# A change to a kernel

A Trainium2 kernel in raw Bass. Each change is traced through the code before it is run; then its result is given, and at the end why.

## The inputs

From the reference program:

~~~python
D_MODEL = 1024
BATCH = 1
SEQ = 256
DEPTH = 1
HEAD_DIM = 64
A_HEADS = 8
B_HEADS = 8
N_SELF_HEADS = A_HEADS + B_HEADS
W_A = A_HEADS * HEAD_DIM
W_B = B_HEADS * HEAD_DIM
MOBA_BLOCK = 256
MOBA_TOPK = 3
MOBA_Q_CHUNK = 64
Q_BLOCK = 128
DSA_KV_RANK = 256
IDX_HEADS = 8
IDX_DIM = 32
DSA_TOPK = 256
REL_BUCKETS = 32
REL_MAX_DIST = 128
X_HEADS = 4
W_X = X_HEADS * HEAD_DIM
MEM_LEN = 256
N_GROUPS = 4
EXPERTS_PER_GROUP = 8
N_EXPERTS = N_GROUPS * EXPERTS_PER_GROUP
EXPERT_TOPK = 2
D_EXPERT = 512
MOE_BLOCK = 256
EPS = 1e-6
NEG = -1e30
OFF_AQ = 0
OFF_AK = OFF_AQ + W_A
OFF_AV = OFF_AK + W_A
OFF_BQ = OFF_AV + W_A
OFF_CKV = OFF_BQ + W_B
OFF_IQ = OFF_CKV + DSA_KV_RANK
OFF_IK = OFF_IQ + IDX_HEADS * IDX_DIM
OFF_IW = OFF_IK + IDX_DIM
OFF_GA = OFF_IW + IDX_HEADS
OFF_GB = OFF_GA + D_MODEL
IN_COLS = OFF_GB + D_MODEL
kernel_name = 'hybrid_moba_dsa_hmoe_block'
_drawn_inputs = setup_inputs
def setup_inputs(seed: int = 0) -> dict:
    key = jax.random.key(seed)
    ks = jax.random.split(key, 26)
    def nrm(k, shape, scale):
        return jax.random.normal(k, shape, jnp.float32) * scale
    def gain(k, shape):
        return 1.0 + 0.02 * jax.random.normal(k, shape, jnp.float32)
    L = DEPTH
    return {
        'x': nrm(ks[0], (BATCH, SEQ, D_MODEL), 1.0),
        'mem': nrm(ks[1], (BATCH, MEM_LEN, D_MODEL), 1.0),
        'rel_bias': nrm(ks[2], (REL_BUCKETS, N_SELF_HEADS), 0.5),
        'final_norm': gain(ks[3], (D_MODEL,)),
        'norm_mix': gain(ks[4], (L, D_MODEL)),
        'w_in': nrm(ks[5], (L, D_MODEL, IN_COLS), D_MODEL ** -0.5),
        'ckv_norm': gain(ks[6], (L, DSA_KV_RANK)),
        'w_uk': nrm(ks[7], (L, DSA_KV_RANK, W_B), DSA_KV_RANK ** -0.5),
        'w_uv': nrm(ks[8], (L, DSA_KV_RANK, W_B), DSA_KV_RANK ** -0.5),
        'w_oa': nrm(ks[9], (L, W_A, D_MODEL), W_A ** -0.5),
        'w_ob': nrm(ks[10], (L, W_B, D_MODEL), W_B ** -0.5),
        'w_out': nrm(ks[11], (L, D_MODEL, D_MODEL), D_MODEL ** -0.5),
        'norm_x': gain(ks[12], (L, D_MODEL)),
        'mem_norm': gain(ks[13], (L, D_MODEL)),
        'wq_x': nrm(ks[14], (L, D_MODEL, W_X), D_MODEL ** -0.5),
        'wk_x': nrm(ks[15], (L, D_MODEL, W_X), D_MODEL ** -0.5),
        'wv_x': nrm(ks[16], (L, D_MODEL, W_X), D_MODEL ** -0.5),
        'wo_x': nrm(ks[17], (L, W_X, D_MODEL), W_X ** -0.5),
        'norm_moe': gain(ks[18], (L, D_MODEL)),
        'w_group': nrm(ks[19], (L, D_MODEL, N_GROUPS), D_MODEL ** -0.5),
        'b_group': nrm(ks[20], (L, N_GROUPS), 0.01),
        'w_router': nrm(ks[21], (L, D_MODEL, N_EXPERTS), D_MODEL ** -0.5),
        'b_router': nrm(ks[22], (L, N_EXPERTS), 0.01),
        'w1': nrm(ks[23], (L, N_EXPERTS, D_MODEL, D_EXPERT), D_MODEL ** -0.5),
        'w3': nrm(ks[24], (L, N_EXPERTS, D_MODEL, D_EXPERT), D_MODEL ** -0.5),
        'w2': nrm(ks[25], (L, N_EXPERTS, D_EXPERT, D_MODEL), D_EXPERT ** -0.5),
    }
def setup_inputs(seed=0):
    import zlib
    import numpy as np
    out = dict(_drawn_inputs(seed))
    spreads = {}
    factors = {'final_norm': 9.034,
     'ckv_norm': 4.828,
     'norm_x': 4.887,
     'mem_norm': 4.769,
     'b_group': 33.496,
     'b_router': 43.473,
     'norm_moe': 8.0}
    for name, (base, spread) in spreads.items():
        noise = np.random.default_rng([zlib.crc32(name.encode()), seed]).standard_normal(out[name].shape)
        drawn = base * np.exp(spread * noise) if base else spread * noise
        out[name] = jnp.asarray(drawn.astype(out[name].dtype))
    for name, factor in factors.items():
        out[name] = (out[name] * factor).astype(out[name].dtype)
    return out
~~~

## The kernel

This version passes the check below. Parts that the changes do not touch are left out, as marked.

~~~python
import math
from contextlib import ExitStack
import numpy as np
import concourse.bass as bass
from concourse import mybir
ALU = mybir.AluOpType
ACT = mybir.ActivationFunctionType
AX_X = mybir.AxisListType.X
F32 = mybir.dt.float32
F32R = mybir.dt.float32r
I32 = mybir.dt.int32
P = 128
T, D = 256, 1024
TT = T // P
KD = D // P
HEADS, HD = 8, 64
W_HEADS = HEADS * HD
RANK = 256
IDX_HEADS, IDX_DIM = 8, 32
TOPK = min(256, T // 4)
BUCKETS, MAX_DIST = 32, 128
MEM, X_HEADS = 256, 4
W_X = X_HEADS * HD
GROUPS, PER_GROUP = 4, 8
EXPERTS = GROUPS * PER_GROUP
D_E = 512
FC = D_E // P
N_RT = GROUPS + EXPERTS
EPS = 1e-6
NEG = -1e30
TAKEN = -3e38
SCALE = HD ** -0.5
C_AQ, C_AK, C_AV, C_BQ = (i * W_HEADS for i in range(4))
C_CKV = 4 * W_HEADS
C_IQ = C_CKV + RANK
C_IK = C_IQ + IDX_HEADS * IDX_DIM
C_GA = C_IK + IDX_DIM + IDX_HEADS
C_GB = C_GA + D
SLOTS = 32
SHARE = P // SLOTS
STEPS = EXPERTS // SHARE
ROUNDS = T // SLOTS
RING = 3
MOE_SLOTS = [9, 6, 7, 1, 2, 3, 4, 5, 8, 0, 10]
MOE_RING = len(MOE_SLOTS)
AGAIN_RING = 8
SLOT = 4096
SLICE = SLOT // SHARE
MOE_CHUNKS = 12
UNROLL = 2
TURNS = STEPS // UNROLL
TURN_CHUNKS = UNROLL * MOE_CHUNKS
ALL_UNITS = STEPS * MOE_CHUNKS
K_ID, K_LT, K_ONE, K_CAUSAL = 0, P, 2 * P, 3 * P
K_SLOT = K_CAUSAL + 3 * P
K_N = K_SLOT + SLOTS
# ... lines 57 to 77 left out
JOBS = (["iq", "ikw", "ckv", "ckvT", "aq0", "aq1", "ak0", "ak1", "av0", "av1", "km", "vm"]
# ... lines 79 to 82 left out
CHUNKS = ["ckv_iq", "aq", "ak", "av", "kx_vx", "ga0", "ga1", "uk_uv", "bq", "gb0", "gb1",
          "oa", "ob", "out0", "out1", "qx_ox"]
LAST_JOB = {"ckv_iq": "ckv", "aq": "aq1", "ak": "ak1", "av": "av1", "kx_vx": "vm", "ga0": "ga1", "ga1": "ga3",
            "uk_uv": "vb1", "bq": "bq1", "gb0": "gb1", "gb1": "gb3", "oa": "oa3", "ob": "ob3", "out0": "out1",
            "out1": "out3", "qx_ox": "xo3"}
PARTS = {"uk_uv": 2, "kx_vx": 2, "qx_ox": 2}
assert (len(CHUNKS) - 1) % RING == MOE_SLOTS[-2]
SPLITS = (["iq", "ikw", "ckv", "aq0", "aq1", "ak0", "ak1", "av0", "av1", "km", "vm"] + [f"ga{i}" for i in range(4)]
          + ["bq0", "bq1", "gb0", "gb1", "gb2", "oa0", "gb3", "oa1", "oa2", "oa3"]
          + [f"ob{i}" for i in range(4)] + [f"out{i}" for i in range(4)] + ["qx"])
SLOT_JOBS = [[], ["km", "vm"], ["ga0", "ga1"], ["ga2", "ga3"], ["bq0", "bq1"], ["gb0", "gb1"], ["gb2", "oa0"],
             ["gb3", "oa1"], ["oa2", "oa3"]]
POOL_LOW = ()
IKW = 4 * IDX_DIM + IDX_HEADS
def low_parts(name):
    by_pool = name in POOL_LOW
    return by_pool, sum((n in POOL_LOW) == by_pool for n in SPLITS[:SPLITS.index(name) + 1])
def landed(name):
    c = CHUNKS.index(name)
    return c % RING, 16 * sum(PARTS.get(CHUNKS[i], 1) for i in range(c % RING, c + 1, RING))
def front_parts(s):
    return sum(PARTS.get(CHUNKS[i], 1) for i in range(s, len(CHUNKS), RING)) if s < RING else 0
def unit_landed(q):
    s = MOE_SLOTS[q % MOE_RING]
    return s, 16 * (front_parts(s) + q // MOE_RING + 1)
def again_landed(j):
    i = j % AGAIN_RING
    s = MOE_SLOTS[i]
    first_time = len(range(i, ALL_UNITS, MOE_RING))
    return s, 16 * (front_parts(s) + first_time + j // AGAIN_RING + 1)
def decoder_layer(nc, x, mem, rel_bias, final_norm, norm_mix, w_in, ckv_norm, w_uk, w_uv, w_oa, w_ob,
                  w_out, norm_x, mem_norm, wq_x, wk_x, wv_x, wo_x, norm_moe, w_group, b_group,
                  w_router, b_router, w1, w3, w2, consts, buckets, below, out):
    with ExitStack() as ctx:
        def sb(name, shape, dt=F32):
            return ctx.enter_context(nc.sbuf_tensor(name, shape, dt))
        def sem(name):
            return ctx.enter_context(nc.semaphore(name))
        slots_own = sb("slots_own", [P, RING, SLOT])
        with ExitStack() as early:
            def sb_early(name, shape):
                return early.enter_context(nc.sbuf_tensor(name, shape, F32R))
# ... lines 125 to 131 left out
        x_sb = sb("x_sb", [P, TT, D])
        xn = sb("xn", [P, TT, D])
        with ExitStack() as early:
            h_high, h_low = (early.enter_context(nc.sbuf_tensor(f"h_{p}", [P, KD, T], F32R)) for p in ("high", "low"))
# ... lines 136 to 152 left out
        memory_kv_data = sb("memory_kv_data", [P, D])
# ... lines 154 to 161 left out
        gain = sb("gain", [P, 5, KD])
# ... lines 163 to 168 left out
        rstd = sb("rstd", [P, 6, 2])
# ... lines 170 to 176 left out
        rs = sb("rs", [P, 4, TT])
        rl = sb("rl", [P, TT, GROUPS + EXPERTS])
        wanted = sb("wanted", [P, TT, 2, 8])
        most = sb("most", [P, 1])
        most_i = sb("most_i", [P, 1], I32)
        mem_sb = ga[:].rearrange("p a b -> p (a b)").rearrange("p (t d) -> p t d", t=TT)
        junk = gb
        relu = xn
        relu4 = relu[:].rearrange("p a b -> p (a b)")[:, 0:4 * 3 * P].rearrange("p (h c) -> p h c", h=4)
        bias_rows = probT[0:2 * HEADS, 0, 0, :]
        one_hot = probT[0:BUCKETS, 1, 0, :]
        below_sb = probT[0:2 * HEADS, 1, 1, :]
        iwT = memory_kv_data[0:IDX_HEADS, 0:T]
        ckvT = iqT
        qxT = iqT
        unpicked = score
        oxT = ckvn
        def flat(buf):
            return buf.rearrange("p a b -> p (a b)")
        xprob = flat(ga[:]).rearrange("p (h t m) -> p h t m", h=X_HEADS, t=TT)
        xprobT = flat(gb[:]).rearrange("p (h m t) -> p h m t", h=X_HEADS, m=2)
        rt = flat(gb[:])[:, 0:14 * TT * EXPERTS].rearrange(
            "p (n t e) -> p n t e", n=14, t=TT)
        fgain = memory_kv_data[:]
        xT = ga
# ... lines 202 to 206 left out
        actT = flat(vb[:])[:, 0:D_E].rearrange("p (f s) -> p f s", f=FC)
        selwT = flat(vb[:])[:, D_E:D_E + T]
        sel = iqT[:, 0].rearrange("p (t e s) -> p t e s", t=TT, e=SHARE)
        selw = iqT[:, 1].rearrange("p (t e s) -> p t e s", t=TT, e=SHARE)
        ident = const[:, K_ID:K_ID + P]
        ps = ctx.enter_context(nc.psum_tensor("ps", [P, 8, 512], F32))
        turned = ps[:, 2:6, :].rearrange("p b (k t) -> p (b k) t", k=2)
        bias_dram = nc.dram_tensor("bias_rows_dram", [2 * HEADS, T + P], F32).ap()
        bias_rep = nc.dram_tensor("bias_rep_dram", [2 * HEADS, P, T + P], F32).ap()
        mem_in, ident_in, const_in, gain_in = sem("mem_in"), sem("ident_in"), sem("const_in"), sem("gain_in")
        iq_in = sem("iq_in")
        x_in = [sem(f"x_in{t}") for t in range(TT)]
        gain0_in = sem("gain0_in")
        small_in, tab_in, bias_out, bias_repeated, bias_in, fgain_in = (
            sem("small_in"), sem("tab_in"), sem("bias_out"), sem("bias_repeated"), sem("bias_in"), sem("fgain_in"))
        slot_in = [sem(f"slot_in{i}") for i in range(MOE_RING)]
        chunk_used = sem("chunk_used")
        half_set = sem("half_set")
        squares = [sem(f"squares{t}") for t in range(TT)]
        rstd_set = [sem(f"rstd_set{t}") for t in range(TT)]
        xn_set = [sem(f"xn_set{t}") for t in range(TT)]
        mem_scaled = [sem(f"mem_scaled{t}") for t in range(TT)]
        turn_done = sem("turn_done")
        h_high_set, h_low_set = sem("h_high_set"), sem("h_low_set")
        split_high = sem("split_high")
        low_set = (sem("low_set_v"), sem("low_set_p"))
        o_split, merge_added, merge_high = sem("o_split"), sem("merge_added"), sem("merge_high")
        biasrow_done, biasrow_set = sem("biasrow_done"), sem("biasrow_set")
# ... lines 235 to 270 left out
        def job(name):
            j = JOBS.index(name)
            return j % 2, j // 2 + 1
        def job_computed(eng, name):
            b, n = job(name)
            eng.wait_ge(proj_done[b], n)
            return ps[:, b, :]
        def job_evacuated(eng, name):
            b, n = job(name)
            eng.wait_ge(proj_free[b], n)
        def evacuates(ins, name):
            ins.then_inc(proj_free[job(name)[0]], 1)
        def chunk(name):
            return ring[CHUNKS.index(name) % RING]
        def w512(name):
            return chunk(name).rearrange("p (k n) -> p k n", k=KD)
        def halves(name):
            return chunk(name).rearrange("p (a k n) -> p a k n", a=2, k=KD)
        def weights(name):
            if name in ("iq", "ckv"):
                return "ckv_iq", halves("ckv_iq")[:, ("iq", "ckv").index(name)]
            if name in ("km", "vm"):
                return "kx_vx", halves("kx_vx")[:, ("km", "vm").index(name)]
            if name == "qx":
                return "qx_ox", halves("qx_ox")[:, 0]
            stem, i = name[:-1], int(name[-1])
            if stem in ("oa", "ob"):
                return stem, chunk(stem).rearrange("p (k n) -> p k n", k=4)[:, :, 256 * i:256 * i + 256]
            c = f"{stem}{i // 2}" if stem in ("ga", "gb", "out") else stem
            return c, w512(c)[:, :, 256 * (i % 2):256 * (i % 2) + 256]
        def part(buf, name):
            k, n = (KD, IKW) if name == "ikw" else weights(name)[1].shape[1:]
            return buf[:, SPLITS.index(name) % 2, 0:k * n].rearrange("p (k n) -> p k n", k=k)
        def pieces(name, buf):
            dst = part(buf, name)
            if name != "ikw":
                return [(weights(name)[1], dst)]
            keys = w_ikw[:, :, 0:IDX_DIM].unsqueeze(2).to_broadcast([P, KD, 4, IDX_DIM])
            return [(keys, dst[:, :, 0:4 * IDX_DIM].rearrange("p k (j d) -> p k j d", j=4)),
                    (w_ikw[:, :, IDX_DIM:], dst[:, :, 4 * IDX_DIM:])]
        def chunk_landed(eng, name):
            s, v = landed(name)
            eng.wait_ge(slot_in[s], v)
        def weights_landed(eng, name):
            if name == "ikw":
                eng.wait_ge(ikw_in, 16)
            elif name == "iq":
                eng.wait_ge(iq_in, 16)
            else:
                chunk_landed(eng, weights(name)[0])
        def weights_split(eng, name):
            by_pool, n = low_parts(name)
            eng.wait_ge(low_set[by_pool], n)
        def low_weights(eng, name):
            eng.wait_ge(split_high, SPLITS.index(name) + 1)
            for (src, low), (_, high) in zip(pieces(name, w_low), pieces(name, w_high)):
                m = eng.tensor_tensor(low, src, high.bitcast(F32), ALU.subtract)
            m.then_inc(low_set[low_parts(name)[0]], 1)
        w_in2, w_out2 = w_in[0], w_out[0]
        block = ctx.enter_context(nc.Block())
        @block.sync
        def _(sp):
            def cols(c0, n):
                return w_in2.rearrange("(p k) n -> p k n", k=KD)[:, :, c0:c0 + n]
            def chunk_done(name):
                if name in SPLITS:
                    weights_split(sp, SPLITS[SPLITS.index(name) - 1])
                    weights_split(sp, name)
                else:
                    job_computed(sp, name)
            def fill(name, parts):
                c = CHUNKS.index(name)
                if c >= RING:
                    chunk_done(LAST_JOB[CHUNKS[c - RING]])
                at = 0
                for src in parts:
                    n = src.shape[1] * src.shape[2]
                    dst = chunk(name)[:, at:at + n].rearrange("p (k n) -> p k n", n=src.shape[2])
                    sp.dma_start(dst, src).then_inc(slot_in[c % RING], 16)
                    at += n
            x_v = x[0].rearrange("(t p) d -> p t d", p=P)
            sp.dma_start(x_sb[:, 0, :], x_v[:, 0, :]).then_inc(x_in[0], 16)
            sp.dma_start(x_sb[:, 1, :], x_v[:, 1, :]).then_inc(x_in[1], 16)
            sp.dma_start(ident, consts[:, 0:P]).then_inc(ident_in, 16)
            sp.dma_start(gain[:, 0, :], norm_mix[0].rearrange("(p k) -> p k", k=KD)).then_inc(gain0_in, 16)
            sp.dma_start(halves("ckv_iq")[:, 0], cols(C_IQ, 256)).then_inc(iq_in, 16)
            sp.dma_start(w_ikw, cols(C_IK, IDX_DIM + IDX_HEADS)).then_inc(ikw_in, 16)
            sp.dma_start(rel_sb[:], rel_bias).then_inc(tab_in, 16)
            sp.dma_start(one_hot, buckets).then_inc(tab_in, 16)
            sp.dma_start(below_sb, below).then_inc(tab_in, 16)
            sp.dma_start(halves("ckv_iq")[:, 1], cols(C_CKV, 256)).then_inc(slot_in[0], 16)
            sp.dma_start(mem_sb, mem[0].rearrange("(t p) d -> p t d", p=P)).then_inc(mem_in, 16)
            sp.dma_start(const[:, P:], consts[:, P:]).then_inc(const_in, 16)
            sp.dma_start(gain_c[:], ckv_norm[0].rearrange("(p k) -> p k", k=2)).then_inc(gain_in, 16)
            with nc.allow_non_contiguous_dma(reason="gains of 1024 numbers, once"):
                sp.dma_start(gain[:, 1, :], mem_norm[0].rearrange("(k p) -> p k", p=P)).then_inc(gain_in, 16)
            fill("aq", [cols(C_AQ, 512)])
            fill("ak", [cols(C_AK, 512)])
            with nc.allow_non_contiguous_dma(reason="gains of 1024 numbers, once"):
                sp.dma_start(gain[:, 2, :], norm_x[0].rearrange("(k p) -> p k", p=P)).then_inc(small_in, 16)
                sp.dma_start(gain[:, 4, :], norm_moe[0].rearrange("(k p) -> p k", p=P)).then_inc(small_in, 16)
                sp.dma_start(w_rt[:, :, 0:GROUPS], w_group[0].rearrange("(k p) n -> p k n", k=KD)).then_inc(small_in, 16)
            sp.dma_start(w_rt[:, :, GROUPS:], w_router[0].rearrange("(k p) n -> p k n", k=KD)).then_inc(small_in, 16)
            sp.dma_start(gain[:, 3, :], norm_moe[0].rearrange("(p k) -> p k", k=KD)).then_inc(small_in, 16)
            sp.dma_start(b_rt[:, 0:GROUPS], b_group.to_broadcast([P, GROUPS])).then_inc(small_in, 16)
            sp.dma_start(b_rt[:, GROUPS:], b_router.to_broadcast([P, EXPERTS])).then_inc(small_in, 16)
# ... lines 377 to 400 left out
            def load_unit(matrix, expert, s, signal):
                src = expert_weights[matrix][:, bass.ds(expert, 1), :]
                sp.dma_start(ring[s].unsqueeze(1), src).then_inc(signal, 16)
            def load_slice(matrix, expert, i, n, s, signal):
                src = expert_weights[matrix][:, expert:expert + SHARE, i * n:(i + 1) * n]
                sp.dma_start(ring[s].rearrange("p (e n) -> p e n", e=SHARE), src).then_inc(signal, 16)
            def load(q):
                step, j = q // MOE_CHUNKS, q % MOE_CHUNKS
                s = MOE_SLOTS[q % MOE_RING]
                if step == 0 and j < 8:
                    load_slice(j % 2, 0, j // 2, SLICE, s, slot_in[s])
                elif step == STEPS - 1 and j >= 8:
                    load_slice(2, step * SHARE, j - 8, SLICE, s, slot_in[s])
                else:
                    load_unit(j // SHARE, step * SHARE + j % SHARE, s, slot_in[s])
# ... lines 416 to 434 left out
            def load_again(turn, expert):
                for j in range(TURN_CHUNKS):
                    sp.wait_ge(chunk_used, sp.snap(turn * TURN_CHUNKS + (ALL_UNITS + j - AGAIN_RING + 1)))
                    sp.sem_inc(chunk_asked, 1)
                    e = sp.snap(expert + (j // MOE_CHUNKS * SHARE + j % SHARE))
                    s, _ = again_landed(j)
                    load_unit(j % MOE_CHUNKS // SHARE, e, s, slot_in[s])
# ... lines 442 to 449 left out
            for t in range(TT):
                sp.wait_ge(out_set[t], 1)
                sp.dma_start(out_v[:, t, :], xn[:, t, :]).then_inc(out_written, 16)
            sp.wait_ge(out_written, 16 * TT)
        @block.tensor
        def _(pe):
            def turn(src, ready):
                for t in range(TT):
                    pe.wait_ge(ready[t], 1)
                    for b in range(4):
                        for k in range(2 * b, 2 * b + 2):
                            m = pe.transpose(turned[:, k, t * P:(t + 1) * P], src[:, t, k * P:(k + 1) * P], ident)
                        if t == TT - 1:
                            m.then_inc(turn_done, 1)
            def turn_residual(b):
                pe.wait_ge(resid_set, b + 1)
                for k in range(2 * b, 2 * b + 2):
                    for t in range(TT):
                        m = pe.transpose(turned[:, k, t * P:(t + 1) * P], x_sb[:, t, k * P:(k + 1) * P], ident)
                m.then_inc(turn_done, 1)
            h = (h_high, h_low)
            def h_ready(n):
                def ready(k):
                    if k % 2 == 0:
                        pe.wait_ge(h_low_set, 4 * n + k // 2 + 1)
                return ready
            def begin(name):
                b, n = job(name)
                if n > 1:
                    pe.wait_ge(proj_free[b], n - 1)
                return ps[:, b, :]
            def end(ins, name):
                ins.then_inc(proj_done[job(name)[0]], 1)
            def columns(name, w, src, blocks, width):
                o = begin(name)
                kk = w.shape[1]
                for i, c in enumerate(blocks):
                    for k in range(kk):
                        m = pe.matmul(o[:, i * width:(i + 1) * width], w[:, k, c * P:(c + 1) * P], src[:, k, :],
                                      start=(k == 0), stop=(k == kk - 1))
                end(m, name)
                return m
            def rows(name, w, src, tiles, c0, n):
                o = begin(name)
                kk = w.shape[1]
                for i, t in enumerate(tiles):
                    for k in range(kk):
                        m = pe.matmul(o[:, i * n:(i + 1) * n], src[:, k, t * P:(t + 1) * P], w[:, k, c0:c0 + n],
                                      start=(k == 0), stop=(k == kk - 1))
                end(m, name)
                return m
            def split_columns(name, src, ready=None):
                o = begin(name)
                weights_split(pe, name)
# ... lines 504 to 513 left out
                end(m, name)
            def split_rows(name, src, ready=None):
                o = begin(name)
                weights_split(pe, name)
                wh, wl = part(w_high, name), part(w_low, name)
                for t in range(TT):
                    for k in range(KD):
                        if ready and t == 0:
                            ready(k)
                        for j, (w, x_) in enumerate(((wh, src[0]), (wl, src[0]), (wh, src[1]))):
                            m = pe.matmul(o[:, t * 256:(t + 1) * 256], x_[:, k, t * P:(t + 1) * P], w[:, k, :],
                                          start=(k + j == 0), stop=(k == KD - 1 and j == 2))
                end(m, name)
            pe.wait_ge(ident_in, 16)
            turn(xn, xn_set)
            pe.wait_ge(tab_in, 48)
            m = pe.matmul(ps[0:2 * HEADS, 7, 0:3 * P], rel_sb[:], one_hot, start=True, stop=True)
            m.then_inc(biasrow_done, 1)
            o = begin("iq")
            wh, wl = part(w_high, "iq"), part(w_low, "iq")
            for j, (w, x_) in enumerate(((wh, h_high), (wl, h_high), (wh, h_low))):
                if j == 1:
                    weights_split(pe, "iq")
                for k in range(KD):
                    if k % 2 == 0 and j != 1:
                        pe.wait_ge((h_high_set, None, h_low_set)[j], k // 2 + 1)
                    for i in range(2):
                        m = pe.matmul(o[:, i * T:(i + 1) * T], w[:, k, i * P:i * P + P], x_[:, k, :],
# ... lines 542 to 554 left out
            def index_logits(b):
                for h in range(4):
                    q = 32 * h
                    pe.matmul(ps[:, 2 + h, 0:P], iqT[q:q + 32, b, 0:P], ikT[q:q + 32, 0:P], start=True, stop=True)
                    m = pe.matmul(ps[:, 2 + h, P:3 * P], iqT[q:q + 32, b, P:T], ikT[q:q + 32, :],
                                  start=True, stop=True)
                m.then_inc(idx_done, 1)
# ... lines 562 to 602 left out
            def turn_probs(n):
                pe.wait_ge(prob_set, n + 1)
                if n >= 1:
                    pe.wait_ge(o_split, n)
                for h in range(2):
                    if n >= 1:
                        pe.wait_ge((probT_copied_a, probT_copied_v)[h], n)
                    for c in range(3):
                        m = pe.transpose(ps[:, 6 + h, c * P:(c + 1) * P], logit[:, n % 2, h, c * P:(c + 1) * P], ident)
                    m.then_inc(probT_done, 1)
# ... lines 613 to 631 left out
            def latent():
                job_evacuated(pe, "ckvT")
                chunk_landed(pe, "uk_uv")
                w = chunk("uk_uv")[:, 0:2048].rearrange("p (a k n) -> p a k n", a=2, k=2)
                columns("kb0", w[:, 0], ckvT, (0, 1), T)
                columns("kb1", w[:, 0], ckvT, (2, 3), T)
                rows("vb0", w[:, 1], ckvT, (0,), 0, 512)
                rows("vb1", w[:, 1], ckvT, (1,), 0, 512)
# ... lines 640 to 658 left out
            def merged_ready(k):
                if k % 2 == 0:
                    pe.wait_ge(merged_set, k // 2 + 1)
# ... lines 662 to 697 left out
            def turn_for_router(i):
                pe.wait_ge(xresid_set, i + 1)
                for j in range(4):
                    k = 4 * (i % 2) + j
                    m = pe.transpose(ps[:, 2 + i, j * P:(j + 1) * P], x_sb[:, i // 2, k * P:(k + 1) * P], ident)
                m.then_inc(xturned, 1)
            def route(t):
                for k in range(KD):
                    if k % 4 == 0:
                        pe.wait_ge(xT_copied, 2 * t + k // 4 + 1)
                    m = pe.matmul(ps[0:N_RT, 6 + t, 0:P], w_rt[:, k, :], xT[:, k, t * P:(t + 1) * P],
                                  start=(k == 0), stop=(k == KD - 1))
                m.then_inc(logitsT_done, 1)
# ... lines 711 to 729 left out
            def start_sum(t):
                for c in range(2):
                    pe.matmul(ps[:, 2 * t + c, :], ident, x_sb[:, t, 512 * c:512 * c + 512],
                              start=True, stop=True, skip_group_check=True)
# ... lines 734 to 742 left out
            pe.matmul(ps[:, 6, 2 * EXPERTS:3 * EXPERTS], one, chosen[:, 1, :], start=False,
                      stop=True).then_inc(count_done, 1)
            start_sum(1)
            pe.wait_ge(count_read, 1)
            for t in range(TT):
                pe.wait_ge(xn_set[t], 2)
            def expert_step(it, unit, slices_in=False, slices_out=False):
                def up_matmul(matrix, k, e, w):
                    return pe.matmul(ps[SLOTS * e:SLOTS * e + SLOTS, 4 + matrix, :],
                                     xeT[:, k, SLOTS * e:SLOTS * e + SLOTS], w,
                                     start=(k == 0), stop=(k == KD - 1), skip_group_check=True)
                def down_matmul(c, f, e, w):
                    return pe.matmul(ps[SLOTS * e:SLOTS * e + SLOTS, 4 + c, :],
                                     actT[:, f, SLOTS * e:SLOTS * e + SLOTS], w,
                                     start=(f == 0), stop=(f == FC - 1), skip_group_check=True)
# ... lines 758 to 826 left out
                def unit(j):
                    s, value = unit_landed(it * MOE_CHUNKS + j)
                    pe.wait_ge(slot_in[s], value)
                    return ring[s]
# ... lines 831 to 834 left out
            with pe.If(fullest > SLOTS):
                with pe.Fori(1, ROUNDS) as r:
                    with pe.If(fullest > r * SLOTS):
                        with pe.Fori(0, TURNS) as g:
                            for u in range(UNROLL):
                                def unit_again(j):
                                    s, value = again_landed(u * MOE_CHUNKS + j)
                                    per_turn = 16 * (TURN_CHUNKS // AGAIN_RING)
                                    pe.wait_ge(slot_in[s], (g + (r - 1) * TURNS) * per_turn + value)
                                    return ring[s]
                                expert_step((g + r * TURNS) * UNROLL + u, unit_again)
            pe.matmul(ps[0:1, 6, 0:1], ident[:, 0:1], ident[:, 0:1], start=True, stop=True).then_inc(moe_done, 1)
        @block.scalar
        def _(act):
            def square(src, n, t, junk, signal):
                return act.activation(junk, src, ACT.Square, accum_out=ssq[:, n, t:t + 1]).then_inc(signal, 1)
            def scaled(src, n, t):
                return act.activation(xn[:, t, :].rearrange("p (k q) -> p k q", k=KD),
                                      src.rearrange("p (q k) -> p k q", k=KD), ACT.Copy, scale=rstd[:, n, t:t + 1])
            def split_turned(n, b, g, high):
                act.wait_ge(turn_done, 4 * n + b + 1)
                for k in range(2 * b, 2 * b + 2):
                    m = act.activation(high[:, k, :], turned[:, k, :], ACT.Copy, scale=gain[:, g, k:k + 1])
                m.then_inc(h_high_set, 1)
            def split_weights(u):
                name = SPLITS[u]
                weights_landed(act, name)
                if u >= 2:
                    job_computed(act, SPLITS[u - 2])
                for src, dst in pieces(name, w_high):
                    m = act.activation(dst, src, ACT.Copy)
                m.then_inc(split_high, 1)
            def after(name):
                u = SPLITS.index(name) + 2
                if u < len(SPLITS):
                    split_weights(u)
            def copy_job(name, dst, src=None):
                o = job_computed(act, name)
                evacuates(act.activation(dst, o if src is None else src(o), ACT.Copy), name)
            act.wait_ge(x_in[0], 16)
            square(x_sb[:, 0, :], 0, 0, xn[:, 0, :], squares[0])
            act.wait_ge(rstd_set[0], 1)
            scaled(x_sb[:, 0, :], 0, 0).then_inc(xn_set[0], 1)
            act.wait_ge(gain0_in, 16)
            split_weights(0)
            for b in range(4):
                split_turned(0, b, 0, h_high)
            split_weights(1)
            act.wait_ge(mem_in, 16)
            square(mem_sb[:, 0, :], 1, 0, junk[:, 0:4, :].rearrange("p a b -> p (a b)"), squares[0])
            copy_job("iq", iqT[:].rearrange("p a b -> p (a b)"))
            after("iq")
            after("ikw")
            act.wait_ge(idx_done, 1)
            act.activation(relu4, ps[:, 2:6, 0:3 * P], ACT.Relu).then_inc(relu_set, 1)
            act.wait_ge(rstd_set[0], 2)
            act.activation(mem_sb[:, 0, :], mem_sb[:, 0, :], ACT.Copy, scale=rstd[:, 1, 0:1]).then_inc(mem_scaled[0], 1)
            act.wait_ge(gain_in, 16 * 2)
            o = job_computed(act, "ckv")
# ... lines 894 to 911 left out
            def pair(buf, i):
                return buf[:, 2 * i:2 * i + 2, :].rearrange("p a b -> p (a b)")
            def by_rows(o):
                return o.rearrange("p (t n) -> p t n", t=TT)
# ... lines 916 to 922 left out
            def exps(n):
                act.wait_ge(max_set, n + 1)
                for h in range(2):
                    for t in range(TT):
                        seg = slice(0, P) if t == 0 else slice(P, 3 * P)
                        j = 2 * h + t
                        m = act.activation(logit[:, n % 2, h, seg], logit[:, n % 2, h, seg], ACT.Exp,
                                           bias=nmax[:, n, j:j + 1], accum_out=esum[:, n, j:j + 1])
                m.then_inc(exp_set, 1)
            def copy_probT(n):
                act.wait_ge(probT_done, 2 * n + 1)
                if n >= 2:
                    act.wait_ge(o_done, n - 1)
                act.activation(probT[:, n % 2, 0, :], ps[:, 6, 0:3 * P], ACT.Copy).then_inc(probT_copied_a, 1)
            def copy_o(n):
                act.wait_ge(o_done, n + 1)
                dst = (oA if n < 4 else oB)[0][:, n % 4, :]
                act.activation(dst.rearrange("p (t c) -> p t c", t=TT), ps[:, 6:8, 3 * P:4 * P],
                               ACT.Copy).then_inc(o_copied, 1)
            def gate_job(branch, i):
                o = job_computed(act, f"{branch}{i}")
                buf = ga if branch == "ga" else gb
                m = act.activation(pair(buf, i), o, ACT.Tanh, scale=0.5)
                evacuates(m, f"{branch}{i}")
# ... lines 947 to 969 left out
            for i in range(4):
                after(f"ob{i}")
                act.wait_ge(merge_added, i + 1)
                act.activation(pair(h_high, i), pair(ga, i), ACT.Copy).then_inc(merge_high, 1)
            act.wait_ge(small_in, 16 * 7)
            for i in range(4):
# ... lines 976 to 981 left out
            def cross_exp(h):
                act.wait_ge(xmax_set, h + 1)
                for t in range(TT):
                    m = act.activation(xprob[:, h, t, :], ps[:, 2 + h, t * MEM:(t + 1) * MEM], ACT.Exp,
                                       scale=qscale[:, t:t + 1], bias=xnmax[:, h, t:t + 1],
                                       accum_out=xsum[:, h, t:t + 1])
                m.then_inc(xexp_set, 1)
            def cross_copy(h):
                act.wait_ge(xpT_done, h + 1)
                act.activation(xprobT[:, h].rearrange("p a b -> p (a b)"), ps[:, 6, :], ACT.Copy).then_inc(xpT_copied_a, 1)
            cross_exp(0)
            cross_exp(1)
# ... lines 994 to 999 left out
            for i in range(4):
                act.wait_ge(xturned, i + 1)
                act.activation(xT[:, 4 * (i % 2):4 * (i % 2) + 4, (i // 2) * P:(i // 2 + 1) * P],
                               ps[:, 2 + i, :].rearrange("p (k t) -> p k t", k=4), ACT.Copy).then_inc(xT_copied, 1)
                if i == 2:
                    square(x_sb[:, 0, :], 3, 0, xn[:, 0, :], squares[0])
            act.wait_ge(logitsT_done, 1)
            act.activation(rlT[:, 0:P], ps[0:N_RT, 6, 0:P], ACT.Copy).then_inc(logitsT_copied, 1)
            act.wait_ge(logitsT_done, 2)
            act.activation(rlT[:, P:T], ps[0:N_RT, 7, 0:P], ACT.Copy).then_inc(logitsT_copied, 1)
            act.wait_ge(rstd_set[0], 4)
            scaled(x_sb[:, 0, :], 3, 0).then_inc(xn_set[0], 1)
            act.wait_ge(rstd_set[1], 4)
            scaled(x_sb[:, 1, :], 3, 1).then_inc(xn_set[1], 1)
            act.wait_ge(rexp_asked, 1)
            act.activation(rt[:, 7], rt[:, 10], ACT.Exp)
            act.activation(rt[:, 13, :, 0:GROUPS], rt[:, 12, :, 0:GROUPS], ACT.Exp).then_inc(rexp_set, 1)
            def expert_step(it):
                act.wait_ge(selwT_done, it + 2)
                act.wait_ge(added, it + 1)
                act.activation(selwT, ps[:, 7, 0:T], ACT.Copy).then_inc(selwT_copied, 1)
                act.wait_ge(chunk_used, it * MOE_CHUNKS + 8)
                act.wait_ge(act_set, it + 1)
                act.activation(silu_sb, ps[:, 4, :].rearrange("p (q f) -> p f q", f=FC), ACT.Silu).then_inc(silu_set, 1)
                act.wait_ge(y_left_done, it + 1)
                act.activation(y_sb[:, 0:512], ps[:, 4, :], ACT.Copy).then_inc(y_copied_a, 1)
            for signal in (selwT_copied, y_copied_a):
                act.sem_inc(signal, 1)
# ... lines 1028 to 1042 left out
            act.wait_ge(frstd_set, 2)
            act.activation(xn[:, 1, :], xn[:, 1, :], ACT.Copy, scale=rstd[:, 5, 1:2]).then_inc(out_set[1], 1)
        @block.vector
        def _(dve):
            steps = [0]
            def mark(ins):
                steps[0] += 1
                ins.then_inc(dve_step, 1)
            def then(ins):
                mark(ins)
                dve.wait_ge(dve_step, steps[0])
            def wait_marked():
                dve.wait_ge(dve_step, steps[0])
            def square(src, n, junk):
                dve.tensor_tensor_reduce(junk, src, src, 1.0, 0.0, ALU.mult, ALU.add,
                                         ssq[:, n, 1:2]).then_inc(squares[1], 1)
            def scaled(src, n):
                return dve.tensor_scalar(xn[:, 1, :].rearrange("p (k q) -> p k q", k=KD),
                                         src.rearrange("p (q k) -> p k q", k=KD), rstd[:, n, 1:2], None, ALU.mult)
            def split_turned(i, b, g, high, low):
                dve.wait_ge(h_high_set, 4 * i + b + 1)
                for k in range(2 * b, 2 * b + 2):
                    m = dve.scalar_tensor_tensor(low[:, k, :], turned[:, k, :], gain[:, g, k:k + 1],
                                                 high[:, k, :].bitcast(F32), ALU.mult, ALU.subtract)
                m.then_inc(h_low_set, 1)
            def after(name):
                u = SPLITS.index(name) + 2
                if u < len(SPLITS) and SPLITS[u] not in POOL_LOW:
                    low_weights(dve, SPLITS[u])
            dve.memset(half[:], -0.5).then_inc(half_set, 1)
            dve.memset(wanted[:], -TAKEN)
            dve.wait_ge(x_in[1], 16)
            square(x_sb[:, 1, :], 0, xn[:, 1, :])
            dve.wait_ge(rstd_set[1], 1)
            scaled(x_sb[:, 1, :], 0).then_inc(xn_set[1], 1)
            dve.wait_ge(gain0_in, 16)
            low_weights(dve, SPLITS[0])
            for b in range(4):
                split_turned(0, b, 0, h_high, h_low)
            low_weights(dve, SPLITS[1])
            dve.wait_ge(tab_in, 48)
            dve.wait_ge(biasrow_done, 1)
            dve.tensor_tensor(bias_rows, ps[0:2 * HEADS, 7, 0:3 * P], below_sb, ALU.add).then_inc(biasrow_set, 1)
            dve.wait_ge(mem_in, 16)
            square(mem_sb[:, 1, :], 1, junk[:, 4:8, :].rearrange("p a b -> p (a b)"))
            after("iq")
            o = job_computed(dve, "ikw")
            dve.tensor_scalar(iwT, o[0:IDX_HEADS, T:2 * T], IDX_HEADS ** -0.5 * IDX_DIM ** -0.5, None, ALU.mult)
            evacuates(dve.tensor_copy(ikT[:], o[:, 0:T]), "ikw")
            after("ikw")
            dve.wait_ge(rstd_set[1], 2)
            dve.tensor_scalar(mem_sb[:, 1, :], mem_sb[:, 1, :], rstd[:, 1, 1:2], None, ALU.mult).then_inc(mem_scaled[1], 1)
            dve.wait_ge(gain_in, 16 * 2)
            dve.wait_ge(const_in, 16)
# ... lines 1097 to 1132 left out
            def logits(n):
# ... lines 1134 to 1142 left out
                dve.scalar_tensor_tensor(buf[:, :, 0:P], ps[:, b0:b0 + 2, 0:P], SCALE,
                                         bias[:, 2 * n:2 * n + 2, P:T], ALU.mult, ALU.add).then_inc(s_read, 1)
                dve.wait_ge(s_read, n + 1)
                if n >= 4:
                    then(dve.tensor_tensor(buf, buf, unpicked[:].unsqueeze(1).to_broadcast([P, 2, 3 * P]), ALU.add))
                dve.tensor_reduce(nmax[:, n, 0:4:2], buf[:, :, 0:P], AX_X, ALU.max, negate=True)
                dve.tensor_reduce(nmax[:, n, 1:4:2], buf[:, :, P:3 * P], AX_X, ALU.max, negate=True).then_inc(max_set, 1)
            def normalise(n):
                dve.wait_ge(exp_set, n + 1)
                then(dve.reciprocal(erec[:, n, :], esum[:, n, :]))
                for h in range(2):
                    for t in range(TT):
                        m = dve.tensor_scalar(logit[:, n % 2, h, segs[t]], logit[:, n % 2, h, segs[t]],
                                              erec[:, n, 2 * h + t:2 * h + t + 1], None, ALU.mult)
                m.then_inc(prob_set, 1)
            def copy_probT(n):
                dve.wait_ge(probT_done, 2 * n + 2)
                if n >= 2:
                    dve.wait_ge(o_done, n - 1)
                dve.tensor_copy(probT[:, n % 2, 1, :], ps[:, 7, 0:3 * P]).then_inc(probT_copied_v, 1)
            def split_o(n):
                dve.wait_ge(o_copied, n + 1)
                high, low = oA if n < 4 else oB
                dve.tensor_tensor(low[:, n % 4, :].rearrange("p (t c) -> p t c", t=TT), ps[:, 6:8, 3 * P:4 * P],
                                  high[:, n % 4, :].bitcast(F32).rearrange("p (t c) -> p t c", t=TT),
                                  ALU.subtract).then_inc(o_split, 1)
            def pair(buf, i):
                return buf[:, 2 * i:2 * i + 2, :].rearrange("p a b -> p (a b)")
# ... lines 1171 to 1202 left out
            def add_residual(name, part_x, signal, shaped=lambda o: o):
                o = job_computed(dve, name)
                evacuates(dve.tensor_tensor(part_x, shaped(o), part_x, ALU.add), name)
                job_evacuated(dve, name)
                dve.sem_inc(signal, 1)
            dve.wait_ge(small_in, 16 * 7)
            dve.tensor_tensor(w_rt[:], w_rt[:], gain[:, 4, :].unsqueeze(2).to_broadcast([P, KD, N_RT]),
                              ALU.mult).then_inc(router_set, 1)
            for i in range(4):
                add_residual(f"out{i}", x_sb[:, :, 256 * i:256 * i + 256], resid_set,
# ... lines 1213 to 1218 left out
            for t in range(TT):
                dve.wait_ge(rstd_set[t], 3)
            dve.tensor_scalar(qscale[:], rstd[:, 2, :], SCALE, None, ALU.mult).then_inc(qscale_set, 1)
            dve.wait_ge(qscale_set, 1)
            def cross_max(h):
                dve.wait_ge(xs_done, h + 1)
                then(dve.tensor_reduce(xnmax[:, h, :], ps[:, 2 + h, :].rearrange("p (t m) -> p t m", t=TT), AX_X,
                                       ALU.max, negate=True))
                dve.tensor_tensor(xnmax[:, h, :], xnmax[:, h, :], qscale[:], ALU.mult).then_inc(xmax_set, 1)
            def cross_normalise(h):
                dve.wait_ge(xexp_set, h + 1)
                then(dve.reciprocal(xrec[:, h, :], xsum[:, h, :]))
                for t in range(TT):
                    m = dve.tensor_scalar(xprob[:, h, t, :], xprob[:, h, t, :], xrec[:, h, t:t + 1], None, ALU.mult)
                m.then_inc(xprob_set, 1)
            def cross_copy(h):
                dve.wait_ge(xpT_done, h + 1)
                dve.tensor_copy(xprobT[:, h].rearrange("p a b -> p (a b)"), ps[:, 7, :]).then_inc(xpT_copied_v, 1)
# ... lines 1237 to 1250 left out
            for t in range(TT):
                dve.wait_ge(rstd_set[t], 4)
                dve.wait_ge(logits_done, t + 1)
                m = dve.scalar_tensor_tensor(rl[:, t, :], ps[:, 6 + t, P:P + N_RT], rstd[:, 3, t:t + 1], b_rt[:],
# ... lines 1255 to 1274 left out
            chosen = rt[:, 8]
            dve.tensor_scalar(chosen, picked, TAKEN / 2, None, ALU.is_lt).then_inc(routed, 1)
            dve.tensor_tensor(rt[:, 12, :, 0:GROUPS], group, wanted[:, :, 0, 0:1].to_broadcast([P, TT, GROUPS]),
                              ALU.subtract)
# ... lines 1279 to 1291 left out
            dve.scalar_tensor_tensor(place, ps[:, 6, 0:2 * EXPERTS].rearrange("p (t e) -> p t e", t=TT), 1.0,
                                     rt[:, 8], ALU.add, ALU.mult).then_inc(moved, 1)
            dve.tensor_reduce(most[:], ps[:, 6, 2 * EXPERTS:3 * EXPERTS], AX_X, ALU.max).then_inc(count_read, 1)
            dve.wait_ge(count_read, 1)
            dve.tensor_copy(most_i[:], most[:]).then_inc(most_set, 1)
            slots = const[:, K_SLOT:K_SLOT + SLOTS].unsqueeze(1).unsqueeze(1).to_broadcast([P, TT, SHARE, SLOTS])
            def expert_step(it, experts, r):
# ... lines 1299 to 1303 left out
                dve.tensor_tensor(selw, sel, weight[:, :, experts].unsqueeze(3).to_broadcast([P, TT, SHARE, SLOTS]),
                                  ALU.mult).then_inc(sel_set, 1)
                for b in range(2):
                    dve.wait_ge(xe_done, it * 2 + b + 1)
                    dve.tensor_tensor(xeT[:, 4 * b:4 * b + 4, :], ps[:, 6 + b, :].rearrange("p (k s) -> p k s", k=4),
                                          gain[:, 3, 4 * b:4 * b + 4].unsqueeze(2).to_broadcast([P, 4, P]),
                                      ALU.mult).then_inc(xe_copied, 1)
                dve.wait_ge(silu_set, it + 1)
                dve.wait_ge(actT_done, it + 1)
                dve.tensor_tensor(act_sb, ps[:, 5, :].rearrange("p (q f) -> p f q", f=FC),
                                  silu_sb.rearrange("p (f q) -> p f q", f=FC), ALU.mult).then_inc(act_set, 1)
                dve.wait_ge(actT_done, it + 2)
                dve.tensor_copy(actT.rearrange("p f s -> p (f s)"), ps[:, 6, :]).then_inc(actT_copied, 1)
# ... lines 1317 to 1325 left out
            with dve.If(fullest > SLOTS):
                with dve.Fori(1, ROUNDS) as r:
                    with dve.If(fullest > r * SLOTS):
                        dve.tensor_scalar(place, place, -float(SLOTS), None, ALU.add).then_inc(moved, 1)
                        with dve.Fori(0, TURNS) as g:
                            for u in range(UNROLL):
# ... lines 1332 to 1335 left out
            for t in (1, 0):
                if t == 0:
                    dve.wait_ge(fsq, 1)
                dve.tensor_tensor(xn[:, t, :].rearrange("p (c n) -> p c n", c=2), ps[:, 2 * t:2 * t + 2, :],
                                  fgain.rearrange("p (c n) -> p c n", c=2), ALU.mult).then_inc(gained, 1)
            dve.wait_ge(gained, 2)
            dve.wait_ge(frstd_set, 1)
            dve.tensor_scalar(xn[:, 0, :], xn[:, 0, :], rstd[:, 5, 0:1], None, ALU.mult).then_inc(out_set[0], 1)
        @block.gpsimd
        def _(pool):
            steps = [0]
            def inverse_rms(n, t, width, signal):
                steps[0] += 1
                pool.tensor_scalar(var[:, n, t], ssq[:, n, t], 1.0 / width, EPS, ALU.mult, ALU.add).then_inc(pool_step, 1)
                pool.wait_ge(pool_step, steps[0])
                pool.tensor_tensor(rstd[:, n, t], var[:, n, t], half[:, t], ALU.pow).then_inc(signal, 1)
            def of_d_model(n):
                for t in range(TT):
                    pool.wait_ge(squares[t], n + 1)
                    inverse_rms(n, slice(t, t + 1), D, rstd_set[t])
            pool.wait_ge(half_set, 1)
            of_d_model(0)
            of_d_model(1)
            pool.wait_ge(csq_done, 2)
            inverse_rms(4, slice(0, 2), RANK, crstd_set)
            def finish_gates(buf, branch):
                for i in range(4):
                    job_evacuated(pool, f"{branch}{i}")
                pool.tensor_scalar(buf[:], buf[:], 0.5, 0.5, ALU.mult, ALU.add).then_inc(gates_set, 1)
            finish_gates(ga, "ga")
            finish_gates(gb, "gb")
            of_d_model(2)
            of_d_model(3)
            for t in range(TT):
                pool.wait_ge(fsq, t + 1)
                inverse_rms(5, slice(t, t + 1), D, frstd_set)
NAMES = ["x", "mem", "rel_bias", "final_norm", "norm_mix", "w_in", "ckv_norm", "w_uk", "w_uv", "w_oa", "w_ob",
         "w_out", "norm_x", "mem_norm", "wq_x", "wk_x", "wv_x", "wo_x", "norm_moe", "w_group", "b_group",
         "w_router", "b_router", "w1", "w3", "w2"]
def kernel(**inputs):
    import concourse.bacc as bacc
    from concourse.bass_utils import run_bass_kernel_spmd
    nc = bacc.Bacc("TRN2", target_bir_lowering=False, num_devices=1, dynamic_dma_scratch_size=1024)
    arrays = {name: np.ascontiguousarray(inputs[name]) for name in NAMES}
    arrays["consts"], arrays["buckets"], arrays["below"] = shape_constants()
    args = [nc.dram_tensor(f"in_{n}", a.shape, mybir.dt.from_np(a.dtype), kind="ExternalInput").ap()
            for n, a in arrays.items()]
    out = nc.dram_tensor("out", (1, T, D), F32, kind="ExternalOutput").ap()
    decoder_layer(nc, *args, out)
    r = run_bass_kernel_spmd(nc, [{f"in_{n}": a for n, a in arrays.items()}], core_ids=[0])
    return r.results[0]["out"]
~~~

## The check

Each version is built for the chip and then run in the instruction-level simulator with its race detector on. The run must end, and the outputs must be finite and agree with the reference within bounds. A version can fail by a data race, a semaphore race, a deadlock, NaN or inf, wrong values, a read of memory that it has not written, or a refusal by the build. The simulator fills memory that was never written with NaN and refuses most reads of bytes that still belong to an earlier tile.

## Change 1, to the kernel above

~~~diff
--- before.py
+++ after.py
@@ -186,6 +186,7 @@
         bias_rows = probT[0:2 * HEADS, 0, 0, :]
         one_hot = probT[0:BUCKETS, 1, 0, :]
         below_sb = probT[0:2 * HEADS, 1, 1, :]
+        gain_rows = memory_kv_data[0:KD, 512:512 + P]
         iwT = memory_kv_data[0:IDX_HEADS, 0:T]
         ckvT = iqT
         qxT = iqT
@@ -216,7 +217,7 @@
         mem_in, ident_in, const_in, gain_in = sem("mem_in"), sem("ident_in"), sem("const_in"), sem("gain_in")
         iq_in = sem("iq_in")
         x_in = [sem(f"x_in{t}") for t in range(TT)]
-        gain0_in = sem("gain0_in")
+        gain0_in, gain0_turned, gain0_set = sem("gain0_in"), sem("gain0_turned"), sem("gain0_set")
         small_in, tab_in, bias_out, bias_repeated, bias_in, fgain_in = (
             sem("small_in"), sem("tab_in"), sem("bias_out"), sem("bias_repeated"), sem("bias_in"), sem("fgain_in"))
         slot_in = [sem(f"slot_in{i}") for i in range(MOE_RING)]
@@ -331,7 +332,7 @@
         @block.sync
         def _(sp):
             def cols(c0, n):
-                return w_in2.rearrange("(p k) n -> p k n", k=KD)[:, :, c0:c0 + n]
+                return w_in2.rearrange("(k p) n -> p k n", p=P)[:, :, c0:c0 + n]
             def chunk_done(name):
                 if name in SPLITS:
                     weights_split(sp, SPLITS[SPLITS.index(name) - 1])
@@ -352,7 +353,7 @@
             sp.dma_start(x_sb[:, 0, :], x_v[:, 0, :]).then_inc(x_in[0], 16)
             sp.dma_start(x_sb[:, 1, :], x_v[:, 1, :]).then_inc(x_in[1], 16)
             sp.dma_start(ident, consts[:, 0:P]).then_inc(ident_in, 16)
-            sp.dma_start(gain[:, 0, :], norm_mix[0].rearrange("(p k) -> p k", k=KD)).then_inc(gain0_in, 16)
+            sp.dma_start(gain_rows, norm_mix[0].rearrange("(k p) -> k p", p=P)).then_inc(gain0_in, 16)
             sp.dma_start(halves("ckv_iq")[:, 0], cols(C_IQ, 256)).then_inc(iq_in, 16)
             sp.dma_start(w_ikw, cols(C_IK, IDX_DIM + IDX_HEADS)).then_inc(ikw_in, 16)
             sp.dma_start(rel_sb[:], rel_bias).then_inc(tab_in, 16)
@@ -525,6 +526,10 @@
                                           start=(k + j == 0), stop=(k == KD - 1 and j == 2))
                 end(m, name)
             pe.wait_ge(ident_in, 16)
+            for _ in range(8):
+                pe.matmul(ps[:, 6, 0:P], ident, ident, start=True, stop=True)
+            pe.wait_ge(gain0_in, 16)
+            pe.transpose(ps[:, 1, 0:KD], gain_rows, ident[0:KD, 0:KD]).then_inc(gain0_turned, 1)
             turn(xn, xn_set)
             pe.wait_ge(tab_in, 48)
             m = pe.matmul(ps[0:2 * HEADS, 7, 0:3 * P], rel_sb[:], one_hot, start=True, stop=True)
@@ -871,12 +876,13 @@
             def copy_job(name, dst, src=None):
                 o = job_computed(act, name)
                 evacuates(act.activation(dst, o if src is None else src(o), ACT.Copy), name)
-            act.wait_ge(x_in[0], 16)
-            square(x_sb[:, 0, :], 0, 0, xn[:, 0, :], squares[0])
-            act.wait_ge(rstd_set[0], 1)
-            scaled(x_sb[:, 0, :], 0, 0).then_inc(xn_set[0], 1)
-            act.wait_ge(gain0_in, 16)
+            for t in range(TT):
+                act.wait_ge(x_in[t], 16)
+                square(x_sb[:, t, :], 0, t, xn[:, t, :], squares[t])
+            act.wait_ge(rstd_set[1], 1)
+            act.activation(xn[:, 1, :], x_sb[:, 1, :], ACT.Copy, scale=rstd[:, 0, 1:2]).then_inc(xn_set[1], 1)
             split_weights(0)
+            act.wait_ge(gain0_set, 1)
             for b in range(4):
                 split_turned(0, b, 0, h_high)
             split_weights(1)
@@ -1056,9 +1062,6 @@
             def square(src, n, junk):
                 dve.tensor_tensor_reduce(junk, src, src, 1.0, 0.0, ALU.mult, ALU.add,
                                          ssq[:, n, 1:2]).then_inc(squares[1], 1)
-            def scaled(src, n):
-                return dve.tensor_scalar(xn[:, 1, :].rearrange("p (k q) -> p k q", k=KD),
-                                         src.rearrange("p (q k) -> p k q", k=KD), rstd[:, n, 1:2], None, ALU.mult)
             def split_turned(i, b, g, high, low):
                 dve.wait_ge(h_high_set, 4 * i + b + 1)
                 for k in range(2 * b, 2 * b + 2):
@@ -1071,12 +1074,12 @@
                     low_weights(dve, SPLITS[u])
             dve.memset(half[:], -0.5).then_inc(half_set, 1)
             dve.memset(wanted[:], -TAKEN)
-            dve.wait_ge(x_in[1], 16)
-            square(x_sb[:, 1, :], 0, xn[:, 1, :])
-            dve.wait_ge(rstd_set[1], 1)
-            scaled(x_sb[:, 1, :], 0).then_inc(xn_set[1], 1)
-            dve.wait_ge(gain0_in, 16)
+            dve.wait_ge(rstd_set[0], 1)
+            dve.tensor_scalar(xn[:, 0, :], x_sb[:, 0, :], rstd[:, 0, 0:1], None, ALU.mult).then_inc(xn_set[0], 1)
+            dve.wait_ge(gain0_turned, 1)
+            dve.tensor_copy(gain[:, 0, :], ps[:, 1, 0:KD]).then_inc(gain0_set, 1)
             low_weights(dve, SPLITS[0])
+            dve.wait_ge(gain0_set, 1)
             for b in range(4):
                 split_turned(0, b, 0, h_high, h_low)
             low_weights(dve, SPLITS[1])
~~~

### Trace

1. Hunks in order.
 - `gain_rows`: a new view, partitions 0 to 7, columns 512 to 639 of `memory_kv_data`.
 - Semaphores `gain0_turned` and `gain0_set` are added.
 - `cols`: row order of `w_in` goes from `(p k)` to `(k p)`.
 - Sync queue: `norm_mix` now lands in `gain_rows` as [8, 128], signal `gain0_in`.
 - Tensor queue: eight matmuls into bank 6, a wait on `gain0_in`, and a transpose into bank 1, columns 0 to 7.
 - Scalar queue: squares of both `x` tiles, the scaling of tile 1, and a wait on `gain0_set`.
 - Vector queue: `scaled` is removed.
 - Vector queue: the tile 1 square goes, tile 0 is scaled, bank 1 is copied to `gain[:, 0, :]`, and there is a self-wait on `gain0_set`.

2. Does the contraction still pair the same features? Previously `xn` was permuted by `"p (q k) -> p k q"`, so block k, position p held feature 8p + k, matching weight row 8p + k. Now `xn[:, 0, :]` is a plain scaled copy, and so is tile 1. Block k, position p of the transpose is feature 128k + p. The new `cols` puts weight row 128k + p at partition p, block k. For k = 0, p = 5 both are 5; for k = 3, p = 5 both are 389; for k = 7, p = 127 both are 1023. The orders agree.

3. Does the gain follow? `gain_rows` holds `norm_mix[128k + p]` at row k, column p. `pe.transpose(ps[:, 1, 0:KD], gain_rows, ident[0:KD, 0:KD])` gives [128, 8] with element (p, k) equal to feature 128k + p. `split_turned` reads `gain[:, g, k:k + 1]` with g = 0. The pairing is right. `gain[:, 3, :]` stays `(p k)` and still meets the retained scalar `scaled(…, 3, t)`, so the expert path is untouched.
 The `mem` path uses `mem_sb` in natural order and gain 1 in `(k p)`, also untouched. The remaining `fill` calls are in left-out lines; the printed ones use `cols`.

4. Are the new operands legal? The transpose input is fp32 on 8 partitions from partition 0, the identity is fp32 8 by 8, and the output is fp32 in one bank, 32 bytes per partition. The eight matmuls take fp32 `ident` for both operands, 128 output columns, inside bank 6. The vector copy reads PSUM and writes SBUF, both fp32. The DMA has rows of 512 contiguous bytes. The weight loads keep a contiguous last dimension of 256 or 512 numbers. All are legal.

5. Is `ident` loaded before the warming matmuls? `pe.wait_ge(ident_in, 16)` precedes them. `gain_rows` is written only by its DMA before `pe.wait_ge(gain0_in, 16)`, the full count of one DMA. No unwritten byte is read.

6. Who else touches those bytes of `memory_kv_data`? `iwT` takes columns 0 to 255, disjoint from 512 to 639. The writes of the memory keys and values and of `fgain` come in left-out lines. Any write that follows a later projection job follows the transpose too, since the Trainium skill ("TensorE: Matmul & The Clock Gate") states that matmuls start and end in program order. The definition of `w_ikw`, a view of 320 numbers, is not printed; whether it lies in this buffer cannot be told. It remains an open risk.

7. Can bank 1 collide? The vector copy waits for `gain0_turned` ≥ 1, after the transpose. The next writer of bank 1 is job `ikw` (index 1, n = 1, so `begin` does not wait). Before it, the `iq` code waits on `h_low_set` up to 4. Those increments come from the vector `split_turned`, after `dve.wait_ge(gain0_set, 1)`, so the read has completed. Meanwhile PE works in banks 2 to 5, then 7 and 0. The "PSUM — Partial Sum Buffer" page of the Trainium skill says different banks run clean, so the copy is safe beside them.

8. Does bank 6 keep anything from the warming? The eight matmuls each have `start=True, stop=True`, so each overwrites. Nothing reads the result. Printed later uses such as `turn_probs` transpose onto it first. Other engines read bank 6 only after signals of later PE work. It closes by PE program order.

9. Tile 0 of `xn`: the scalar square writes it as junk, `squares[0]` goes to 1, the pool sets `rstd_set[0]` to 1, and vector scales into it. That chain orders both write after write and the read of `x_sb[:, 0, :]`, since the scalar engine waited for `x_in[0]` at 16. Tile 1: the scalar engine waits for `x_in[1]`, squares, then waits for `rstd_set[1]` ≥ 1 before overwriting the junk. Also ordered. PE waits for each `xn_set[t]` ≥ 1, with one increment each so far.

10. `squares[1]` now gets increment 1 from the scalar engine and increment 2 from the vector `square(mem_sb[:, 1, :], 1, …)`. Could the second meet the pool's wait for 1? Vector reaches it only after `h_high_set` ≥ 1 in `split_turned`. The scalar engine gives that after its own wait on `rstd_set[1]` ≥ 1, which the pool increments after its `squares[1]` ≥ 1 wait. So the first wait is already past, and the two increments are ordered. `squares[0]` remains with one engine here.

11. Removed waits: vector loses `x_in[1]` and `gain0_in`. Its later reads of `x_sb[:, 1, :]` follow through scalar, pool and PE signals. `gain[:, 0, :]` is now written by vector itself; the self-wait on `gain0_set` guards its use as a per-partition scalar, the hazard that "VectorE: DVE Perf Modes" in the Trainium skill warns of. Scalar waits for `gain0_set` too.

12. Is there a cycle? Scalar squares need only `x_in`. Pool needs `half_set`, the first vector instruction. Vector then needs `rstd_set[0]` and `gain0_turned`; PE gives the latter after two DMAs and before `turn`. Vector issues the copy before `low_weights` for `iq`, which waits for `split_high` ≥ 1. Scalar runs `split_weights(0)` before its wait on `gain0_set`. PE `turn` needs both `xn_set`, neither of which depends on it. Nothing closes a loop.

13. The removed vector `scaled` has no remaining printed caller; both n = 3 calls are scalar ones. Left-out vector lines could hold one, but `xn_set[t]` reaches its required 2 from the scalar calls alone.

14. Weighing: no printed line yields a fault. The riskiest new access is the vector read of bank 1 against job `ikw`, closed by the `h_low_set` waits behind `gain0_set`. The remaining doubt is an unseen view over columns 512 to 639. The forecast is that the version passes.

Verdict before the run: it passes the check (chance of passing: 84 in 100).

### Result

The version passed the check. It also gave the right result on a Trainium2 chip.

## Why change 1 passed

A near version failed with a data race:

~~~text
PsumBankConflict: PSUM bank conflict (core 0): PE WRITE(ps) and the earlier DVE READ(ps) both use PSUM bank 7, partitions 0-31, and nothing orders them: the earlier instruction is DVE instruction #4 and engine PE is only synchronized with DVE instructions through #3.
Prior Instruction I-4548 : DVE TensorCopy wait:S[gain0_turned]>=1 out=[dt.float32@gain_set:[[40, 128], [1, 8]]] in=[dt.float32@ps_set+3968:[[4096, 128], [1, 8]]]  update:S[gain0_set]++1
[cut]
~~~

From that version to this one:

~~~diff
--- before.py
+++ after.py
@@ -530,5 +530,5 @@
                 pe.matmul(ps[:, 6, 0:P], ident, ident, start=True, stop=True)
             pe.wait_ge(gain0_in, 16)
-            pe.transpose(ps[:, 7, 3 * P:3 * P + KD], gain_rows, ident[0:KD, 0:KD]).then_inc(gain0_turned, 1)
+            pe.transpose(ps[:, 1, 0:KD], gain_rows, ident[0:KD, 0:KD]).then_inc(gain0_turned, 1)
             turn(xn, xn_set)
             pe.wait_ge(tab_in, 48)
@@ -1078,5 +1078,5 @@
             dve.tensor_scalar(xn[:, 0, :], x_sb[:, 0, :], rstd[:, 0, 0:1], None, ALU.mult).then_inc(xn_set[0], 1)
             dve.wait_ge(gain0_turned, 1)
-            dve.tensor_copy(gain[:, 0, :], ps[:, 7, 3 * P:3 * P + KD]).then_inc(gain0_set, 1)
+            dve.tensor_copy(gain[:, 0, :], ps[:, 1, 0:KD]).then_inc(gain0_set, 1)
             low_weights(dve, SPLITS[0])
             dve.wait_ge(gain0_set, 1)
~~~

The easiest place to break is the short trip of the `norm_mix` gain through PSUM. Vector must finish reading it before the tensor engine writes that bank again.

In the near version the transpose went to bank 7, columns 384 to 391. The next bank 7 write is the `rel_sb` matmul into `ps[0:2 * HEADS, 7, 0:3 * P]`. Only `xn_set`, `tab_in` and earlier waits stand before it. `xn_set[0]` comes from vector instruction #3 (two memsets, then `tensor_scalar`), while the copy is #4. The message says exactly this: PE is "only synchronized with DVE instructions through #3". The part shown does not print the PE instruction; that matmul is the likely one. Disjoint columns do not help, because the bank and partitions 0-31 are shared.

In this version bank 1 is next due for job `ikw`. Before it, the `iq` loop waits on `h_low_set` up to 6 // 2 + 1 = 4. Vector raises that only in `split_turned`, after `dve.wait_ge(gain0_set, 1)`, so the copy has completed. The `ikw` issue itself is in left-out lines.

The rule is that accesses by two engines to one PSUM bank and quadrant must be ordered. It comes from the message and the Trainium skill's "PSUM — Partial Sum Buffer".

The trace in hindsight. Step 7 decided it: it named `ikw` as the next writer of bank 1 and the `h_low_set` waits behind `gain0_set`.

Step 13 is false where it says `xn_set[t]` reaches 2 "from the scalar calls alone". The n = 3 scalar calls give one increment each; the first for `xn_set[0]` is vector's `tensor_scalar`, and the first for `xn_set[1]` is scalar's new `activation`. The required count of 2 still holds.

Step 4 is false where it says that the weight loads have a last dimension of "256 or 512 numbers": the `w_ikw` load, `cols(C_IK, IDX_DIM + IDX_HEADS)`, has 40. That dimension is contiguous too, so the conclusion stands.

Step 6 left open a view overlapping columns 512 to 639, and steps 3, 7, 8 and 13 lean on left-out lines; the pass settles these for the simulator, and the right result on the chip agrees.

To carry over. When a change borrows a PSUM bank for a brief transpose and copy, find the next tensor write to that bank and quadrant, whatever its columns, and check that a wait before it is raised only after the copy has completed.
